# Hybrid trunk: convolution, two gated feed-forward layers, banded attention, final norm

A Trainium2 kernel in Tile, and a series of changes to it. Each change is traced through the code, then its result is given.

The kernel keeps a 512-token, 1024-wide residual in `h` and takes it through a convolution block, a feed-forward layer, banded attention with sinks and relative bias, a second feed-forward layer and a final norm. Most weights arrive by `load` into `raw` tiles and are split into high and low F32R parts, so that one product becomes `w` high times `x` high and low plus `w` low times `x` high. The second feed-forward layer computes 2 x 2 block products with seven multiplications each (`SEVEN`), which accumulate in PSUM chains named x, y, z and w. TensorE fills PSUM tiles that come from `one_of` or from `rooms`; VectorE and ScalarE read them out into SBUF, and GpSimd multiplies gate by up. Pools hand out slots, the dependencies between tiles order the engines, and `tc.issue_after` adds order on one engine.

## The inputs

The reference program's inputs, by name, type and shape:

~~~text
x: float32 [1, 512, 1024]
norm_mix: float32 [2, 1024]
norm_ffn: float32 [2, 1024]
conv_w_pw1: float32 [1, 1024, 2048]
conv_b_pw1: float32 [1, 2048]
conv_w_dw: float32 [1, 31, 1024]
conv_b_dw: float32 [1, 1024]
conv_ln_g: float32 [1, 1024]
conv_ln_b: float32 [1, 1024]
conv_w_pw2: float32 [1, 1024, 1024]
conv_b_pw2: float32 [1, 1024]
norm_kv: float32 [1024]
w_kv: float32 [1024, 512]
w_q: float32 [1, 1024, 1024]
w_o: float32 [1, 1024, 1024]
sinks: float32 [1, 16]
rel_bias: float32 [32, 16]
ffn_w_up: float32 [2, 1024, 5632]
ffn_w_down: float32 [2, 2816, 1024]
norm_final: float32 [1024]
~~~

## The kernel

This version passes the check below. Parts that the changes do not touch are left out, as marked.

~~~python
from contextlib import ExitStack, nullcontext
from itertools import chain
import numpy as np
import concourse.bass as bass
import concourse.tile as tile
from concourse import mybir
from concourse.masks import make_identity
from concourse._compat import with_exitstack
F32 = mybir.dt.float32
F32R = mybir.dt.float32r
AF = mybir.ActivationFunctionType
ALU = mybir.AluOpType
PSUM = bass.MemoryType.PSUM
DRAM = bass.MemoryType.DRAM
P = 128
D = 1024
S = 512
FF = 2816
KT = D // P
FT = FF // P
TAPS = 31
PAD = TAPS - 1
NH = 16
HD = 64
NBLK = S // P
BAND = 2 * P
NBUCKET = 32
EPS = 1e-6
NEG = -1e30
N_WARM = 6
# ... lines 31 to 33 left out
FIRST = [(4, "A11"), (3, "A12"), (4, "A12"), (5, "A11"), (8, "A12"), (5, "A12"),
         (6, "A11"), (7, "A11"), (9, "A12"), (6, "A12"), (10, "A12"), (7, "A12")]
N_MID = 2
LAST = FT // 2 - 1
TWO = [(p, a) for a in ("A11", "A12", "S4", "S1") for p in range(2)]
TWO += [(0, "S2"), (1, "S2"), (0, "S3"), (0, "A22"), (1, "S3"), (1, "A22")]
DUO = [(0, "A11"), (1, "A11"), (0, "S1"), (0, "S2"), (1, "S2"), (0, "S4"), (0, "S3"), (1, "S3"), (0, "A12"), (0, "A22"),
       (1, "S1"), (1, "A22"), (1, "A12"), (1, "S4")]
SEVEN = ("A11 B11", "S1 T1", "S2 T2", "A12 B21", "S3 T3", "S4 B22", "A22 T4")
LOWS = ((0, 2, 4), (6, 8))
N_POOL = ((13, 13, 12, 12), (17, 15, 15, 15))
Q_HEADS = [g * 8 + s * 4 + j for g in range(2) for j in range(4) for s in range(2)]
HEAD_COLS = np.concatenate([np.arange(h * HD, (h + 1) * HD) for h in Q_HEADS])
PARAM_COLS = {}
# ... lines 48 to 52 left out
NPARAM = _c
def ups(pair):
    return [("up", 0, pair, half, which) for half in range(2) for which in range(2)]
SUMS = {"S1": ("A21", "A22"), "S2": ("A11", "S1"), "S3": ("A21", "A11"), "S4": ("A12", "S2")}
def blocks_of(kind, pair):
# ... lines 58 to 112 left out
PLAN = chunk_plan()
NATIVE = {i for i in range(PLAN.index(("up", 0, 1, 0, 0)))}
UNITS = [c[:2] for c in PLAN if is_block(c) and c[2] == "S1"]
EARLY = (0, sum(u[0] == "up0" for u in UNITS), 9)
BLOCKS = [u + (f"A{a}",) for a in (11, 12, 21, 22) for u in UNITS]
CHUNKS = [("pw1", w * KT + ct) for ct in range(1, KT) for w in range(2)] + [
    c for c in dict.fromkeys(PLAN) if not is_block(c)] + BLOCKS
CHUNK_AT = {c: i for i, c in enumerate(CHUNKS)}
# ... lines 121 to 179 left out
def hybrid_trunk(ctx: ExitStack, tc: tile.TileContext, xT, W, prm_in, wdw_in, sinks, relb, onehot, fin, lead, out):
    nc = tc.nc
    cpool = ctx.enter_context(tc.tile_pool(name="const", bufs=1))
    quads = ctx.enter_context(tc.tile_pool(name="quads", bufs=11))
    wpool = ctx.enter_context(tc.tile_pool(name="wts", bufs=4))
    tmp = ctx.enter_context(tc.tile_pool(name="tmp", bufs=5))
    small = ctx.enter_context(tc.tile_pool(name="small", bufs=4))
    dpool = ctx.enter_context(tc.tile_pool(name="dram", bufs=1, space=DRAM))
    ctr = [0]
    def uid(s):
        ctr[0] += 1
        return f"{s}{ctr[0]}"
    room, stay = ExitStack(), ExitStack()
    ctx.enter_context(room)
    ctx.enter_context(stay)
    psum_at = [room.enter_context(tc.tile_pool(name="ps8", bufs=8, space=PSUM))]
    last_bank, rooms, spare, turn, alone = [], [], [], [0], [0]
    def one_of(pool):
        return pool.tile([P, 512], F32, tag="bank", name=uid("bank"))
    def bank():
        if spare:
            spare.append(spare.pop(0))
            return rooms[spare[-1]][:, 0].rearrange("p a s -> p (a s)") if spare[-1] is not None else one_of(last_bank[0])
        turn[0] = (turn[0] + alone[0]) % 8
        return one_of(last_bank[0] if turn[0] == 7 else psum_at[0])
    def three_rooms():
        stay.close()
        psum_at[0] = stay.enter_context(tc.tile_pool(name="rooms", bufs=1, space=PSUM))
        rooms[:] = [psum_at[0].tile([P, 2, 2, 256], F32, tag=f"room{n}", name=uid("rooms")) for n in range(3)]
    def quad(dt=F32R):
        return quads.tile([P, 4, 512], dt, tag="quad", name=uid("quad"))
    def temp():
        return tmp.tile([P, 512], F32, tag="tmp", name=uid("tmp"))
# ... lines 213 to 216 left out
    DMA_AHEAD, SPLIT_AHEAD = 9, 3
    lo_engine = [nc.vector]
    biased = [None]
    latest, additions, paced = [], [], [False]
    summed, added, preparing, share, loaded, pooled, withheld = {}, set(), [iter(())], [0, 0], [], [None], []
    def is_sum(c):
        return is_block(c) and c[2][0] == "S"
    def chunk(c, name=None):
        if name is not None:
            c = c[:2] + (name,)
        if not is_sum(c):
            return W[CHUNK_AT[c]]
        assert c in added
        return summed[c]
    def load(upto):
        while stream["dma"] < min(len(PLAN), upto):
            i = stream["dma"]
            r = wpool.tile([P, 1024], F32, tag="raw", name=uid("raw"), bufs=6)
# ... lines 235 to 240 left out
    def copy_sums(name, lo, hi):
        i = CHUNK_AT[UNITS[lo] + (SUMS[name][0],)]
        t = dpool.tile([P, hi - lo, 1024], F32, tag=uid("sum"), name=uid("sum"))
# ... lines 244 to 246 left out
    def prepare():
# ... lines 248 to 251 left out
        for n, c in enumerate(todo):
# ... lines 253 to 258 left out
            if paced[0]:
                tc.add_manual_dep(additions[-1], latest[1].name,
# ... lines 261 to 267 left out
    def advance():
# ... lines 269 to 275 left out
        while stream["split"] < min(len(PLAN), u + SPLIT_AHEAD):
# ... lines 277 to 281 left out
            hi = wpool.tile([P, 1024], F32R, tag="whi", name=uid("whi"))
            lo = wpool.tile([P, 1024], F32R, tag="wlo", name=uid("wlo"))
# ... lines 284 to 319 left out
    due = [0.0]
    def get(*key):
        advance()
        pace()
        due[0] += rate[0]
        tick(int(due[0]))
        due[0] -= int(due[0])
        i = stream["use"]
        assert PLAN[i] == key, (PLAN[i], key)
        stream["use"] += 1
        hi, lo = splits.pop(i)
        n = {"kv": 4, "up": 4, "q": 4}.get(key[0], 2)
        sh = dict(a=n)
        return tuple(w and w.rearrange("p (a b) -> p a b", **sh) for w in (hi, lo))
    stamp = [None]
    def mm3(out, w, x, start, stop, **kw):
        if w[1] is None:
            stamp[0] = nc.tensor.matmul(out, w[0], x, start=start, stop=stop).ins
            return
        nc.tensor.matmul(out, w[0], x[0], start=start, stop=False, **kw)
        nc.tensor.matmul(out, w[0], x[1], start=False, stop=False, **kw)
        stamp[0] = nc.tensor.matmul(out, w[1], x[0], start=False, stop=stop, **kw).ins
    class Act:
        def __init__(self, n, w=512):
            self.per = 2048 // w
            self.q = [tuple(quads.tile([P, self.per, w], F32R, tag="quad", name=uid("quad")) for _ in range(2))
                      for _ in range(-(-n // self.per))]
# ... lines 347 to 349 left out
    class Pairs:
        def __init__(self, n, w=512):
            self.per = 1024 // w
            self.q = [quads.tile([P, self.per, 2, w], F32R, tag="quad", name=uid("quad")) for _ in range(-(-n // self.per))]
        def both(self, i):
            return self.q[i // self.per][:, i % self.per]
        def __getitem__(self, i):
            b = self.both(i)
            return b[:, 0, :], b[:, 1, :]
    def mm2(out, w, x, e, start, stop):
        return nc.tensor.matmul(*((out[:, 0, :], w[1], x[:, 0, :]) if e else (out, w[0], x)), start=start, stop=stop).ins
    ALL = slice(0, S)
    HALF = (slice(0, 256), slice(256, 512))
    hT = cpool.tile([P, KT, S], F32, tag="h", name="h")
    h = [hT[:, i, :] for i in range(KT)]
    prm = cpool.tile([P, NPARAM], F32, tag="prm", name="prm")
    wdw = cpool.tile([P, KT, TAPS], F32, tag="wdw", name="wdw")
    w1 = [None] + [quads.tile([P, 2, KT, P], F32, tag="quad", name=uid("w1")) for _ in range(1, KT)]
    both = [wpool.tile([P, 1024], F32, tag="raw", name=uid("both"), bufs=6) for _ in range(KT // 2)]
    x_first = [both[k // 2][:, k % 2 * 512:k % 2 * 512 + 256] for k in range(KT)]
    def w1_of(ct, w, k):
        if ct:
            return w1[ct][:, w, k, :]
        c = k % 2 * 512 + 256 + w * P
        return both[k // 2][:, c:c + P]
    def load_x(tok):
        for i in range(0, KT, 2):
# ... lines 377 to 385 left out
    warm = small.tile([P, 4], F32, tag="warm", name="warm")
# ... lines 387 to 395 left out
    ones_c = cpool.tile([P, 1], F32, tag="ones_c", name="ones_c")
    nc.gpsimd.memset(ones_c, 1.0)
    ones_b = cpool.tile([P, 2], mybir.dt.bfloat16, tag="ones_b", name="ones_b")
    nc.gpsimd.memset(ones_b, 1.0)
    ones_b = ones_b[:, 0:1]
    ones_m = cpool.tile([P, P], F32, tag="ones_m", name="ones_m")
# ... lines 402 to 405 left out
    ident = cpool.tile([P, P], F32, tag="ident", name="ident")
    make_identity(nc, ident)
    mean_m = cpool.tile([P, P], F32, tag="mean_m", name="mean_m")
    nc.gpsimd.memset(mean_m, 1.0 / D)
    mhalf = cpool.tile([P, 4], F32, tag="mhalf", name="mhalf")
# ... lines 411 to 414 left out
    class Rms:
        def __init__(self, bc, tok=ALL, eng=nc.gpsimd):
            self.acc = None
            self.bc, self.tok, self.w = bc, tok, tok.stop - tok.start
            self.eng = eng
            self.stage, self.pinned = 0, False
# ... lines 421 to 430 left out
        def step1(self):
# ... lines 432 to 438 left out
            ms = small.tile([P, 4], F32, tag="ms", name=uid("ms"))
            mean = nc.vector.tensor_scalar(ms[:, 0:n], st[:, 0:n], 1.0 / D, EPS, op0=ALU.mult, op1=ALU.add).ins
            self.rs = small.tile([P, 4], F32, tag="rs", name=uid("rs"))
# ... lines 442 to 453 left out
            return mm.ins
        def step2(self):
            self.step1()
            if self.stage == 2:
# ... lines 458 to 466 left out
    def new_bc():
        return tmp.tile([P, 512], F32, tag="rsbc", name=uid("rsbc"), bufs=2)
    def split_scaled(dst, src, g):
        nc.scalar.mul(dst[0], src, g)
        return nc.vector.scalar_tensor_tensor(dst[1], src, g, f32(dst[0]), op0=ALU.mult, op1=ALU.subtract)
    def split(dst, src, negative=False):
        if negative:
            nc.scalar.mul(dst[0], src, -1.0)
            nc.vector.scalar_tensor_tensor(dst[1], src, -1.0, f32(dst[0]), op0=ALU.mult, op1=ALU.subtract)
            return
        nc.scalar.copy(dst[0], src)
        nc.vector.tensor_sub(dst[1], src, f32(dst[0]))
    def cut(pair, tok):
        return pair[0][:, tok], pair[1][:, tok]
    def accs(w):
        if w == 512:
            return [bank() for _ in range(4)]
        return [b[:, e * w:(e + 1) * w] for b in (bank(), bank()) for e in range(2)]
    def opens(m, w):
        return w == 512 or m % 2 == 0
    def closes(m, w):
        return w == 512 or m % 2 == 1
# ... lines 489 to 510 left out
    def let_go():
        b, rs_bc, into = held.pop(0)
        nc.vector.tensor_mul(b, b, rs_bc)
        nc.vector.tensor_add(into, b, into)
    def ffn_part(layer, part, xg, tok, rms, on_h=None, twin=False, plain=None, mid=None):
        lo, hi = HALVES0[part]
        hid = ffn_up(layer, lo, hi, xg, tok, rms, twin, plain)
# ... lines 518 to 541 left out
    def ffn_up(layer, lo, hi, xg, tok, rms, twin=False, plain=None):
        w = tok.stop - tok.start
        hid = (Pairs if twin else Act)(2 * (hi - lo), w)
        def evac(pair, banks):
# ... lines 546 to 573 left out
            for m in range(2):
                t1, t2 = temp()[:, 0:w], temp()[:, 0:w]
                nc.vector.tensor_mul(t1, banks[m], rs_bc)
                nc.scalar.activation(t1, t1, AF.Silu)
                nc.vector.tensor_mul(t2, banks[2 + m], rs_bc)
                pool_op(nc.gpsimd.tensor_mul(t2, t1, t2))
                split(hid[2 * (pair - lo) + m], t2)
        pending, turn = [], None
        for pair in range(lo, hi):
            if twin:
                full = banks = [bank().rearrange("p (a s) -> p a s", a=2) for _ in range(4)]
            elif w == 256:
                full = [bank(), bank()]
                banks = [b[:, e * w:(e + 1) * w] for b in full for e in range(2)]
            else:
                full = banks = accs(w)
            for half in range(2):
                for which in range(2):
                    whi, wlo = get("up", layer, pair, half, which)
                    order = [(k, m) for k in range(4) for m in range(2)]
                    if half == 1:
                        order = [(k, m) for m in range(2) for k in range(4)]
                    if twin:
                        for e, m, k in wide_narrow(which, half == 0):
                            sl = slice(m * P, (m + 1) * P)
                            with tc.issue_after(turn) if turn and which + m else nullcontext():
                                mm2(banks[which * 2 + m], (whi[:, k, sl], wlo[:, k, sl]), xg.both(half * 4 + k)[:, :, tok],
                                    e, half == 0 and k == 0 and not e, half == 1 and k == 3 and e != which)
                        order = ()
                    for k, m in order:
                        sl = slice(m * P, (m + 1) * P)
                        x = plain[:, half * 4 + k, :] if wlo is None else cut(xg[half * 4 + k], tok)
                        mm3(banks[which * 2 + m], (whi[:, k, sl], wlo and wlo[:, k, sl]), x,
                            half == 0 and k == 0 and opens(m, w), half == 1 and k == 3 and closes(m, w))
                    if twin and half == 0 and which == 1 or pending and half + which == 0:
                        turn = rms.step1()
                    if half == 1 and which == 0:
                        for p in pending:
                            evac(*p)
                        pending = []
            turn = None
            if pair == lo and not twin:
                pending.append((pair, full))
            else:
                evac(pair, full)
        return hid
    class Next:
        def __init__(self, gains, x=None, bc=None, tok=ALL, eng=nc.gpsimd, plain=None):
            self.gains, self.tok, self.eng, self.plain = gains, tok, eng, plain
            self.x, self.rms = x, None
            self.bc = bc
        def on_h(self, i):
            if self.x is None:
                self.x = {self.gains[0]: Act(KT)}
            if self.rms is None:
# ... lines 629 to 642 left out
    class Rows:
        def __init__(self, gain, pool):
            self.gain, self.pool = gain, pool
            self.rms = Rms(new_bc(), ALL, nc.vector)
            self.x = [quads.tile([P, 4, 2, 256], F32R, tag="quad", name=uid("x"))]
            self.x += [quads.tile([P, 2, 2, 2, 256], F32R, tag="quad", name=uid("x")) for _ in range(2)]
            self.block = {"B11": [self.x[0][:, k] for k in range(4)]}
            for s in range(2):
                self.block[f"B2{s + 1}"] = [self.x[1 + k // 2][:, k % 2, s] for k in range(4)]
# ... lines 652 to 658 left out
        def sums(self, t1):
            f = [quad(F32) for _ in range(2)]
            for i in range(KT):
                with tc.issue_after(self.rms.squared):
                    nc.scalar.mul(f[i // 4][:, i % 4, :], h[i], col(self.gain, i))
            b11, b12, b21, b22 = (x[:, :, s] for x in f for s in HALF)
            yield
            for name, t, f, a, b in (("T1", t1, nc.vector.tensor_sub, b11, b12), ("T2", b11, nc.vector.tensor_add, b22, t1),
                                     ("T3", b12, nc.vector.tensor_sub, b22, b12), ("T4", b21, nc.vector.tensor_sub, b11, b21)):
                with tc.issue_after(latest[1]):
                    f(t, a, b)
                yield
                both = quads.tile([P, 4, 2, 256], F32R, tag="quad", name=uid("rows"))
                self.block[name] = [both[:, k] for k in range(4)]
                split([both[:, :, e] for e in range(2)], t, name == "T2")
                yield
    class Gates:
        def __init__(self, rows, at):
            self.rows, self.at = rows, at
        def __getitem__(self, k):
            _, m, s = k
            up, gate = self.at
            return self.rows[:, up:gate + 1:gate - up, m, s, :]
        def part(self, m, which):
            return self.rows[:, self.at[1 - which], m]
    PARTNER = dict(n.split() for n in SEVEN)
    def product(key, block, r, opens, between=None, after=None):
        w = [x.rearrange("p (a k c) -> p a k c", a=2, k=4) for x in get_seven(*key)]
        for which in range(2):
            if which and between is not None:
                between()
            for k in range(4):
                with tc.issue_after(after) if after else nullcontext():
                    x = [b[k] for b in block] if len(block) == 2 else [block[k][:, e] for e in range(2)]
                    mm3(r[:, which], [v[:, which, k, :] for v in w], x,
                        opens and which == 0 and k == 0, which == 1 and k == 3, skip_group_check=True)
                after = None
    turned = [False]
    def wide_narrow(narrow_first, opens):
        wide, narrow = ([(e, b, k) for b in range(2) for k in range(4)] for e in range(2))
        if not narrow_first:
            return wide + narrow
        heads = wide[0::4] if opens else []
        return heads + narrow + [x for x in wide if x not in heads]
    def product2(key, block, r, opens):
        w = [x.rearrange("p (a k c) -> p a k c", a=2, k=4) for x in get_seven(*key)]
        for e, which, k in wide_narrow(turned[0], opens):
            to, x = (r[:, which, 0, :], block[k][:, 0, :]) if e else (r[:, which], block[k])
            stamp[0] = nc.tensor.matmul(to, w[e][:, which, k, :], x, start=opens and not e and k == 0,
                                        stop=k == 3 and e != turned[0], skip_group_check=True).ins
        turned[0] = not turned[0]
    def new_chain(pool=None):
        return (one_of(pool) if pool else bank()).rearrange("p (a s) -> p a s", a=2)
    class SevenPair:
        def __init__(self, kind, pair, rows, c, early=None, apart=False, at=None):
            self.kind, self.pair, self.rows, self.c, self.early, self.apart = kind, pair, rows, c, early or {}, apart
            self.p1 = self.early.get("A11")
            self.chains, self.at, self.begun = {}, at or {}, set()
        def take(self, a, after=None):
            c11, c12, c21, c22 = (self.c[:, m, s] for m in range(2) for s in range(2))
            chain = "w" if self.apart and a == "S4" else CHAINS[a][0]
            first = chain not in self.chains
            if first:
                at = self.at.get(chain)
                self.chains[chain] = new_chain(at) if at in (None, *last_bank) else rooms[at][:, 0]
            r = self.chains[chain]
            product((self.kind, self.pair, a), self.rows.block[PARTNER[a]], r, first, after=after)
            if a == "A11":
                if "A12" in self.early:
                    nc.vector.tensor_add(c11, r, self.early["A12"])
                else:
                    nc.scalar.copy(c11, r)
            elif a == "S1" and self.p1 is not None:
                nc.scalar.copy(c11, self.early["A12"])
                nc.vector.scalar_tensor_tensor(c22, r, -1.0, self.p1, op0=ALU.mult, op1=ALU.subtract)
            elif a == "S1":
                nc.scalar.mul(c22, r, -1.0)
                if self.apart:
                    nc.vector.tensor_add(c12, r, c12)
            elif a == "S2" and self.p1 is not None:
                nc.vector.tensor_add(c12, r, self.p1)
            elif a == "S2" and self.apart:
                nc.vector.tensor_add(c12, r, c12)
            elif a == "S2":
                nc.scalar.copy(c12, r)
            elif a == "A12":
                nc.vector.tensor_add(c11, r, c11)
            elif a == "S3":
                nc.vector.tensor_sub(c22, c22, r)
            elif a == "S4" and self.apart:
                nc.scalar.copy(c12, r)
            elif a == "S4":
                nc.vector.tensor_add(c12, r, c12)
            elif a == "A22" and self.p1 is not None:
                nc.vector.scalar_tensor_tensor(c21, r, -1.0, self.p1, op0=ALU.mult, op1=ALU.subtract)
            elif a == "A22":
                nc.scalar.mul(c21, r, -1.0)
        def take2(self, a):
            g, s = CHAINS[a][1:]
            c, chain = self.c[:, g, s], CHAINS[a][0]
            first = chain not in self.chains
            if first:
                self.chains[chain] = rooms[self.at[chain]]
            r = self.chains[chain]
            product2((self.kind, self.pair, a), self.rows.block[PARTNER[a]], r, first)
            main, rest = (r[:, :, e, :] for e in range(2))
            add = nc.vector.tensor_sub if g else nc.vector.tensor_add
            if (g, s) in self.begun:
                add(c, c, rest)
            elif g:
                nc.scalar.mul(c, rest, -1.0)
            else:
                nc.scalar.copy(c, rest)
            self.begun.add((g, s))
            add(c, c, main)
        def gates(self):
            c = self.c
            rs_bc = self.rows.rms.step2().rearrange("p (s q) -> p s q", s=2)
            for m in range(2):
                gate, up = (c.part(m, e) if self.kind == "up" else c[:, m, :, e, :] for e in range(2))
                nc.vector.tensor_mul(gate, gate, rs_bc)
                nc.scalar.activation(gate, gate, AF.Silu)
                if self.kind == "up0":
                    nc.vector.tensor_mul(up, up, rs_bc)
                pool_op(nc.gpsimd.tensor_mul(gate, gate, up))
            return c
    CHAINS = {"A11": ("x", 0, 0), "S1": ("z", 1, 1), "S2": ("x", 0, 1), "A12": ("y", 0, 0), "S3": ("x", 1, 1),
# ... lines 786 to 788 left out
    class Low:
        NAMES = [n.split() for n in SEVEN]
        def __init__(self, pairs, kept):
            self.pairs, self.n, self.forms = pairs, len(pairs) * 2, {}
            self.blocks = {f"B{m + 1}{s + 1}": kept[:, :, m, s, :] for m in range(2) for s in range(2)}
            b11, b12, b21, b22 = self.blocks.values()
            self.after = {"B11": [("T1", b11, nc.gpsimd.tensor_sub, b11, b12)],
                          "T1": [("T2", b11, nc.gpsimd.tensor_add, b22, b11), ("T3", b12, nc.gpsimd.tensor_sub, b22, b12)],
                          "T2": [("T4", b11, nc.gpsimd.tensor_sub, b11, b21)]}
            for i in range(2):
                self.form(i)
        def form(self, i):
# ... lines 801 to 803 left out
            self.forms[b] = hi, lo = [quads.tile([P, 8, 256], F32R, tag="quad", name=uid("form")) for _ in range(2)]
            step = 2 if i < 2 else self.n
            for u in (slice(u, u + step) for u in range(0, self.n, step)):
                split((hi[:, u], lo[:, u]), self.blocks[b][:, u], b == "T2")
                for t, out, f, x, y in self.after.get(b, ()):
                    pool_op(f(out[:, u], x[:, u], y[:, u]))
                    self.blocks[t] = out
        def run(self, rs, at):
            chains = {}
            for i, (a, b) in enumerate(self.NAMES):
                chain, g, s = CHAINS[a]
                first = chain not in chains
                if first:
                    chains[chain] = rooms[at[chain]].rearrange("p a b s -> p a (b s)")
                for u, pair in enumerate(self.pairs):
                    whi, wlo = get_seven("low", pair, a)
                    if u == 0 and i:
                        self.form(i + 1)
                    for t in range(2):
                        out = chains[chain][:, t]
                        for e in range(2):
                            xh, xl = (f[:, 2 * u + e, t * P:(t + 1) * P] for f in self.forms[b])
                            ws = slice(e * 512, (e + 1) * 512)
                            for j, (x, w) in enumerate(((xh, whi), (xh, wlo), (xl, whi))):
                                with tc.issue_after(stamp[0]):
                                    stamp[0] = nc.tensor.matmul(
                                        out, x, w[:, ws], start=first and u == 0 and e == 0 and j == 0,
                                        stop=u == len(self.pairs) - 1 and e == 1 and j == 2, skip_group_check=True).ins
                for t in range(2):
                    to, scale = rows_of(g, 2 * s + t), (rs[1] if g else rs[0])[:, 2 * s + t:2 * s + t + 1]
                    src = chains[chain][:, t].rearrange("p (i c) -> p i c", i=4)
                    nc.vector.scalar_tensor_tensor(to, src, scale, to, op0=ALU.mult, op1=ALU.add)
# ... lines 836 to 838 left out
    inv_s = cpool.tile([P, P], F32, tag="inv_s", name="inv_s")
    nc.gpsimd.memset(inv_s, -1.0 / 256)
    W2 = 256
    N_RAW = 2
    N_EARLY = (8, 4, 5, 3)
# ... lines 844 to 847 left out
    rms1 = Rms(None, HALF[1])
    def norm_x(rms, tok, pb=None):
        pb = rms.spread() if pb is None else pb
        for i in range(KT):
# ... lines 852 to 856 left out
    keep = kept.enter_context(tc.tile_pool(name="keep", bufs=4))
    with tc.tile_pool(name="conv", bufs=2) as cv:
        a_pad = [cv.tile([P, PAD + S], F32, tag=f"apad{ct}", name=uid("apad"), bufs=1) for ct in range(KT)]
        for a in a_pad:
            nc.gpsimd.memset(a[:, 0:PAD], 0.0)
        class Pw1:
            def __init__(self, hf, ct, x=None, mid=None, turn=False, mids=()):
                tok = HALF[hf]
                self.ct, self.tok = ct, tok
                self.pb = bank()
                self.last = []
                if turn:
                    for k in range(KT):
                        for w in range(2):
                            mm = nc.tensor.matmul(self.pb[:, w * W2:(w + 1) * W2], w1_of(ct, w, k), x[k],
                                                  start=k == 0 and w == 0, stop=k == KT - 1 and w == 1)
                    self.last = [mm.ins, mm.ins]
                    return
                for w in range(2):
                    with tc.issue_after(mid()) if w and mid else nullcontext():
                        for k in range(KT):
                            after = None
                            if mids and k == KT // 2:
                                with tc.issue_after(mm.ins):
                                    after = mids[w]()
                            with tc.issue_after(after) if after else nullcontext():
                                mm = nc.tensor.matmul(self.pb[:, w * W2:(w + 1) * W2], w1_of(ct, w, k),
                                                      x[k] if x else xg[k][:, tok], start=k == 0, stop=k == KT - 1)
                    self.last.append(mm.ins)
# ... lines 886 to 896 left out
        class Half:
            def __init__(self, hf, after=()):
                self.hf, self.after, self.last = hf, after, ()
                self.y = quads.tile([P, KT, W2], F32, tag="quad", name=uid("y"))
                self.shift = None
                self.st = None
                self.n_steps = sum(TAPS - n + 1 for n in N_POOL[hf]) + KT + 10
            def taps(self, ct, c):
# ... lines 905 to 911 left out
                for i in range(nd):
                    while pi * nd < n_pool * (i + 1):
                        j = nd + pi
                        pr = cv.tile([P, W2], F32, tag="pr", name=uid("pr"), bufs=8)
# ... lines 916 to 945 left out
            def squares(self, p):
                self.sq = []
                for ct in (2 * p, 2 * p + 1):
# ... lines 949 to 951 left out
                    sq = cv.tile([P, W2], F32, tag="sq", name=uid("sq"), bufs=2)
                    nc.scalar.square(sq, yt)
                    self.sq.append(sq)
            def adds(self, p):
                yy = cv.tile([P, W2], F32, tag="yy", name=uid("yy"), bufs=1)
# ... lines 957 to 959 left out
            def sums(self, p):
                if self.st is None:
                    self.st = bank()
                if self.hf and p < KT // 2 - 1:
                    for f, t in enumerate(self.added):
                        mm = nc.tensor.matmul(self.st[:, f * W2:(f + 1) * W2], ones_m, t,
                                              start=p == 0 and f == 0, stop=False)
                    return mm.ins
                for e in range(2):
                    ct = 2 * p + e
                    for f, t in enumerate((self.y[:, ct, :], self.sq[e])):
                        mm = nc.tensor.matmul(self.st[:, f * W2:(f + 1) * W2], ones_m, t,
                                              start=ct == 0 and f == 0, stop=ct == KT - 1 and f == 1)
                return mm.ins
            def scales_a(self):
# ... lines 975 to 979 left out
                mv = small.tile([P, 2], F32, tag="mv", name=uid("mv"))
                nc.vector.tensor_scalar(mv, pt[:, 0:2], 1.0 / D, None, op0=ALU.mult)
                m2 = small.tile([P, 2], F32, tag="m2", name=uid("m2"))
                nc.vector.tensor_mul(m2, pt[:, 0:2], mv)
                nc.vector.tensor_sub(pt[:, 4:6], pt[:, 2:4], m2)
                var = small.tile([P, 2], F32, tag="var", name=uid("var"))
                self.varied = nc.vector.tensor_scalar(var, pt[:, 4:6], 1.0 / D, EPS, op0=ALU.mult, op1=ALU.add).ins
                self.mv, self.var = mv, var
            def scales_b(self):
                mv, var = self.mv, self.var
                rr = small.tile([P, 2], F32, tag="rr", name=uid("rr"))
# ... lines 991 to 999 left out
            def rows(self, split_z):
# ... lines 1001 to 1004 left out
                else:
                    zz = quads.tile([P, KT, W2], F32, tag="quad", name=uid("z"))
# ... lines 1007 to 1015 left out
            def background(self):
# ... lines 1017 to 1043 left out
                yield from self.rows(True)
        def pw2(z, nxt):
            for g in range(2):
                banks = accs(W2)
# ... lines 1048 to 1053 left out
        sk = cpool.tile([P, NH], F32, tag="sk", name="sk")
        lhs = cv.tile([NBUCKET + 1, NH], F32, tag="lhs", name="lhs", bufs=1)
        oh = cv.tile([NBUCKET + 1, 3 * P], F32, tag="oh", name="oh", bufs=1)
        fs = cv.tile([NH, 3 * P], F32, tag="fs", name="fs", bufs=1)
        fd = dpool.tile([P, NH, 3 * P], F32, tag="fd", name="fd")
# ... lines 1059 to 1146 left out
        plain = quads.tile([P, KT, W2], F32, tag="quad", name=uid("plain"))
# ... lines 1148 to 1162 left out
        def mid():
            room = [q[:, n, :] for q in (quad(F32), quad(F32)) for n in range(4)]
            room[4:4] = [keep.tile([P, 512], F32, tag="c11", name=uid("c11")) for _ in range(4)]
# ... lines 1166 to 1176 left out
    def read_bias(gp, jp):
        bias[gp, jp] = at.tile([P, 4, BAND], F32, tag="bias", name=uid("bias"), bufs=3)
# ... lines 1179 to 1184 left out
    class Rows0:
        rms = None
        def __init__(self, x, h0_, h1_):
            self.f = h0_, h1_
            self.block = {f"B{j + 1}{s + 1}": [[x[j * 4 + k][e][:, HALF[s]] for k in range(4)] for e in range(2)]
                          for j in range(2) for s in range(2)}
        def step2(self):
            return bc0
        def sums(self):
            for i in range(KT):
                with tc.issue_after(n1.rms.turned), tc.issue_after(latest[0]):
                    nc.scalar.mul(self.f[1][:, i, :], h[i][:, HALF[1]], col("ffn0", i))
                yield
            b11, b12, b21, b22 = (f[:, j * 4:j * 4 + 4] for j in range(2) for f in self.f)
            t1 = wpool.tile([P, 4, 256], F32, tag="raw", name=uid("t1"), bufs=6)
            for n, (name, t, f, a, b) in enumerate((
                    ("T1", t1, nc.vector.tensor_sub, b11, b12), ("T2", b11, nc.vector.tensor_add, b22, t1),
                    ("T3", b12, nc.vector.tensor_sub, b22, b12), ("T4", b21, nc.vector.tensor_sub, b11, b21))):
                with tc.issue_after(latest[1]):
                    f(t, a, b)
                yield
                if n == 3:
                    self.block[name] = self.block["B12"]
                    for q in range(2):
                        room = x0["ffn0"].q[q][:, :, :, HALF[1]]
                        split([room[:, :, e] for e in range(2)], t[:, 2 * q:2 * q + 2])
                    yield
                    return
                both = z0.tile([P, 2, 4, 256], F32R, tag="z0", name=uid("rows"), bufs=4)
                self.block[name] = [[both[:, e, k] for k in range(4)] for e in range(2)]
                split([both[:, e] for e in range(2)], t, name == "T2")
                yield
    part2 = ExitStack()
    z0 = part2.enter_context(tc.tile_pool(name="part2", bufs=4))
    plain1 = z0.tile([P, KT, W2], F32, tag="z0", name=uid("plain1"), bufs=4)
# ... lines 1220 to 1230 left out
    for group in GROUPS0:
# ... lines 1232 to 1235 left out
        for n, (pair, a) in enumerate(part2_products(group)):
            if pair not in open_pairs:
                if pair % 2:
                    c = quads.tile([P, 2, 2, 2, 256], F32, tag="quad", name=uid("up"))
                else:
                    c = z0.tile([P, 2, 2, 2, 256], F32, tag="z0", name=uid("up"), bufs=4)
# ... lines 1242 to 1258 left out
        if last:
# ... lines 1260 to 1262 left out
            at = attn.enter_context(tc.tile_pool(name="attn", bufs=2))
# ... lines 1264 to 1272 left out
    if True:
# ... lines 1274 to 1279 left out
        kq = quads.tile([P, 2, 512], F32, tag="quad", name="kq")
        vq = quads.tile([P, 4, 2, 2, HD], F32, tag="quad", name=uid("vq"))
# ... lines 1282 to 1310 left out
        def query(gp, jp, on_step=None):
            qs[gp, jp] = None
            banks = [bank() for _ in range(2)]
            for half in range(2):
# ... lines 1315 to 1318 left out
                for n, (k, m) in enumerate(order):
                    sl = slice(m * P, (m + 1) * P)
                    mm3(banks[m], (whi[:, k, sl], wlo[:, k, sl]), xq[half * 4 + k], half == 0 and k == 0, half == 1 and k == 3)
                    if n % 4 == 3:
                        if half == 1:
                            if m == 0:
                                qs[gp, jp] = quads.tile([P, 2, 512], F32, tag="quad", name=uid("qs"))
# ... lines 1326 to 1329 left out
        def pair(gp, jp, n0):
# ... lines 1331 to 1338 left out
            for _ in units:
                sc = at.tile([P, 4, 1 + BAND], F32, tag="sc", name=uid("sc"), bufs=4)
                nc.gpsimd.tensor_copy(sc[:, :, 0].rearrange("p (g e) -> p g e", g=2), sinks4)
                scs.append(sc)
                m4s.append(small.tile([P, 4], F32, tag="m4", name=uid("m4")))
# ... lines 1344 to 1361 left out
            for (n, k0, nk), sc, m4 in zip(units, scs, m4s):
                w = nk * P
                sm = small.tile([P, 4], F32, tag="sm", name=uid("sm"))
# ... lines 1365 to 1374 left out
            for (n, k0, nk), sc in zip(units, scs):
                for kb_ in range(nk):
# ... lines 1377 to 1380 left out
                    pr = at.tile([P, 512], F32, tag="prt", name=uid("prt"), bufs=4)
# ... lines 1382 to 1395 left out
            if n0 == 0:
                os_[gp, jp] = quad()
            qt = slice(n0 * P, (n0 + 2) * P)
            src = po.rearrange("p u (j q) -> p j u q", j=2)
            hi, lo = (os_[gp, jp][:, 2 * a:2 * a + 2, qt].rearrange("p j (u q) -> p j u q", u=2) for a in range(2))
# ... lines 1401 to 1413 left out
                pass
        xq = x["mix1"]
        query(0, 0)
        room.close()
        last_bank.append(room.enter_context(tc.tile_pool(name="ps1", bufs=1, space=PSUM)))
        psum_at[0] = stay.enter_context(tc.tile_pool(name="ps7", bufs=7, space=PSUM))
        turn[0], alone[0] = 7, 1
        pipe = pipeline()
        def step():
            next(pipe, None)
# ... lines 1424 to 1427 left out
        for part in range(2):
            for g in range(2):
                def heads_of(kt):
                    return tuple(os_[part, kt // 2][:, 2 * a + kt % 2, :] for a in range(2))
                if part == 0:
                    ws = [get("o", kp, g) for kp in range(2)]
                    banks = {}
                    for m0, kp in ((0, 0), (0, 1), (2, 0), (2, 1)) if g else ((0, 0), (2, 0), (0, 1), (2, 1)):
                        order = [(k, m) for k in range(2) for m in (m0, m0 + 1)]
                        if kp:
                            order = [(k, m) for m in (m0, m0 + 1) for k in range(2)]
                        for k, m in order:
                            if m not in banks:
                                banks[m] = bank()
                            mm3(banks[m], [w[:, k, m * P:(m + 1) * P] for w in ws[kp]], heads_of(2 * kp + k),
                                kp == 0 and k == 0, kp == 1 and k == 1)
# ... lines 1444 to 1450 left out
                for m in range(4):
                    i = g * 4 + m
                    nc.vector.tensor_add(h[i], banks[m], h[i])
                    nxt.on_h(i)
            if part == 0:
                drain(pipe)
                attn.close()
                seven = ExitStack()
                pool7 = seven.enter_context(tc.tile_pool(name="seven", bufs=2))
                nxt = Rows("ffn1", pool7)
    flips = iter([(t, g) for t in range(NBLK) for g in range(2)])
    def flip():
        t, g = next(flips)
        b = bank()
        for i in range(4):
            nc.tensor.transpose(b[:, i * P:(i + 1) * P], h[g * 4 + i][:, t * P:(t + 1) * P], ident)
        nc.scalar.copy(rows_of(g, t), b.rearrange("p (i c) -> p i c", i=4))
    share[0] = 1 / 4
    kept = pool7.tile([P, 10, 2, 2, 256], F32, tag="kept", name=uid("kept"), bufs=1)
    def place(pair, temp):
        return Gates(kept, (temp, pair + 4 if pair < 6 else pair - 4))
    turn[0] = alone[0] = 0
    two = [SevenPair("up", p, nxt, place(p, p), apart=True, at=dict(x=last_bank[0]) if p else None) for p in range(2)]
    steps = nxt.sums(kept[:, 9].rearrange("p m s q -> p (m s) q"))
    for n, (p, a) in enumerate(TWO):
        two[p].take(a)
        if n == 3:
            nxt.rms.step1()
        for _ in range((1, 2)[n in (2, 3, 4, 5)]):
            next(steps, None)
        if n == 8:
            nxt.rms.step2()
        if 4 <= n < 12:
            flip()
        if a == "A22":
            two[p].gates()
    three_rooms()
    def duo(pair, temp, x, z):
        sevens = [SevenPair("up", pair + e, nxt, place(pair + e, temp + e), at=dict(x=x[e], z=z, y=(z, x[0])[e])) for e in range(2)]
        for n, (e, a) in enumerate(DUO):
            sevens[e].take2(a)
            if n in (9, 13):
                sevens[e].gates()
    duo(2, 2, (0, 1), 2)
    duo(4, 0, (1, 0), 2)
    duo(6, 0, (0, 1), 2)
    signed = nxt.rms.rs, cpool.tile([P, 4], F32, tag="nrs", name="nrs")
    nc.vector.tensor_scalar(signed[1], signed[0], -1.0, None, op0=ALU.mult)
    Low(LOWS[0], kept[:, 4:10]).run(signed, dict(x=1, z=0, y=2))
    duo(8, 0, (2, 0), 1)
    solo = SevenPair("up", LAST, nxt, Gates(kept, (6, 7)), at=dict(x=last_bank[0], z=2, y=0))
    for i, n in enumerate(SEVEN):
        solo.take(n.split()[0])
        if i == 1:
            low = Low(LOWS[1], kept[:, 2:6])
    c = solo.gates()
    hid = quads.tile([P, 2, 2, 512], F32R, tag="quad", name=uid("hid"))
    for m in range(2):
        split([hid[:, e, m].rearrange("p (s q) -> p s q", s=2) for e in range(2)], c.part(m, 0))
    low.run(signed, dict(x=0, z=2, y=1))
    gain = quads.tile([P, 2, D], F32, tag="quad", name=uid("gain"))[:, 0]
    nc.sync.dma_start(gain, fin.to_broadcast([P, D]))
    spare[:] = [None, 1, 2, 0]
    whole = [get("down", 1, LAST, g) for g in range(2)]
    order = {}
    def then(eng, op):
        with tc.issue_after(order[eng]) if eng in order else nullcontext():
            order[eng] = op().ins
    blocks, ends = [], NBLK - 1
    def piece(b, g, i0, i1):
        room, ss, _ = blocks[b]
        cols, rs = slice(i0 * P, i1 * P), nxt.rms.rs[:, b:b + 1]
        whi, wlo = whole[g]
        acc = bank()[:, 0:(i1 - i0) * P]
        with tc.issue_after(order["t"]) if "t" in order else nullcontext():
            for k in range(2):
                xh, xl = (hid[:, e, k, b * P:(b + 1) * P] for e in range(2))
                for n, (x, w) in enumerate(((xh, whi), (xh, wlo), (xl, whi))):
                    mm = nc.tensor.matmul(acc, x, w[:, k, cols], start=k == 0 and n == 0, stop=k == 1 and n == 2)
        order["t"] = mm.ins
        v, s = room[:, g, cols], ss[:, g + i0 // 2:g + i0 // 2 + 1]
        then("v", lambda: nc.vector.scalar_tensor_tensor(
            v.rearrange("p (i c) -> p i c", c=P), acc.rearrange("p (i c) -> p i c", c=P), rs,
# ... lines 1534 to 1539 left out
    def power(b, n):
        blocks[b][2] = last = small.tile([P, 1], F32, tag="rs1", name=uid("rs1"))
# ... lines 1542 to 1555 left out
    for b in range(NBLK):
        blocks.append([quads.tile([P, 4, 512], F32, tag="quad", name=uid("room")),
                       small.tile([P, 8], F32, tag="ss", name=uid("ss")), None])
# ... lines 1559 to 1585 left out
def kernel(**inputs):
# ... lines 1587 to 1602 left out
    args = [nc.dram_tensor(n, a.shape, mybir.dt.from_np(a.dtype), kind="ExternalInput").ap()
            for n, a in arrays.items()]
    args.append(nc.dram_tensor("out_0_dram", (S, D), F32, kind="ExternalOutput").ap())
# ... lines 1606 to 1610 left out
~~~

## The check

Each version is built for the chip and then run in the instruction-level simulator with its race detector on. The run must end, and the outputs must be finite and agree with the reference within bounds. A version can fail by a data race (a PSUM bank conflict among them), a semaphore race, a deadlock, NaN or inf, wrong values, a read of memory that it has not written, or a refusal by the build. The simulator fills memory that was never written with NaN and refuses most reads of bytes that still belong to an earlier tile. Tile gives a tile its slot at its first write; tiles of one tag take their slots in the order in which the code first writes them, while other ready work may be reordered; a deadlock over slots is found when the kernel is built.

## Change 1, to the kernel above

This one passes the check and is taken as given; a later change starts from it.

~~~diff
--- before.py
+++ after.py
@@ -35,8 +35,7 @@
          (6, "A11"), (7, "A11"), (9, "A12"), (6, "A12"), (10, "A12"), (7, "A12")]
 N_MID = 2
 LAST = FT // 2 - 1
-TWO = [(p, a) for a in ("A11", "A12", "S4", "S1") for p in range(2)]
-TWO += [(0, "S2"), (1, "S2"), (0, "S3"), (0, "A22"), (1, "S3"), (1, "A22")]
+TWO = [(p, a) for a in ("A11", "A12", "S4", "S1", "S2", "S3", "A22") for p in range(2)]
 DUO = [(0, "A11"), (1, "A11"), (0, "S1"), (0, "S2"), (1, "S2"), (0, "S4"), (0, "S3"), (1, "S3"), (0, "A12"), (0, "A22"),
        (1, "S1"), (1, "A22"), (1, "A12"), (1, "S4")]
 SEVEN = ("A11 B11", "S1 T1", "S2 T2", "A12 B21", "S3 T3", "S4 B22", "A22 T4")
@@ -594,11 +593,12 @@
                     if half == 1:
                         order = [(k, m) for m in range(2) for k in range(4)]
                     if twin:
-                        for e, m, k in wide_narrow(which, half == 0):
-                            sl = slice(m * P, (m + 1) * P)
-                            with tc.issue_after(turn) if turn and which + m else nullcontext():
-                                mm2(banks[which * 2 + m], (whi[:, k, sl], wlo[:, k, sl]), xg.both(half * 4 + k)[:, :, tok],
-                                    e, half == 0 and k == 0 and not e, half == 1 and k == 3 and e != which)
+                        for m, e in ((m, e) for m in range(2) for e in ((0, 1), (1, 0))[half]):
+                            for k in range(4):
+                                sl = slice(m * P, (m + 1) * P)
+                                with tc.issue_after(turn) if turn and which + m else nullcontext():
+                                    mm2(banks[which * 2 + m], (whi[:, k, sl], wlo[:, k, sl]), xg.both(half * 4 + k)[:, :, tok],
+                                        e, half == 0 and k + e == 0, half == 1 and k == 3 and not e)
                         order = ()
                     for k, m in order:
                         sl = slice(m * P, (m + 1) * P)
@@ -693,20 +693,15 @@
                     mm3(r[:, which], [v[:, which, k, :] for v in w], x,
                         opens and which == 0 and k == 0, which == 1 and k == 3, skip_group_check=True)
                 after = None
-    turned = [False]
-    def wide_narrow(narrow_first, opens):
-        wide, narrow = ([(e, b, k) for b in range(2) for k in range(4)] for e in range(2))
-        if not narrow_first:
-            return wide + narrow
-        heads = wide[0::4] if opens else []
-        return heads + narrow + [x for x in wide if x not in heads]
     def product2(key, block, r, opens):
         w = [x.rearrange("p (a k c) -> p a k c", a=2, k=4) for x in get_seven(*key)]
-        for e, which, k in wide_narrow(turned[0], opens):
-            to, x = (r[:, which, 0, :], block[k][:, 0, :]) if e else (r[:, which], block[k])
-            stamp[0] = nc.tensor.matmul(to, w[e][:, which, k, :], x, start=opens and not e and k == 0,
-                                        stop=k == 3 and e != turned[0], skip_group_check=True).ins
-        turned[0] = not turned[0]
+        for which in range(2):
+            for k in range(4):
+                nc.tensor.matmul(r[:, which], w[0][:, which, k, :], block[k], start=opens and k == 0, stop=False,
+                                 skip_group_check=True)
+            for k in range(4):
+                stamp[0] = nc.tensor.matmul(r[:, which, 0, :], w[1][:, which, k, :], block[k][:, 0, :], start=False, stop=k == 3,
+                                            skip_group_check=True).ins
     def new_chain(pool=None):
         return (one_of(pool) if pool else bank()).rearrange("p (a s) -> p a s", a=2)
     class SevenPair:
~~~

## Change 2, to the kernel above

~~~diff
--- before.py
+++ after.py
@@ -594,7 +594,8 @@
                     if half == 1:
                         order = [(k, m) for m in range(2) for k in range(4)]
                     if twin:
-                        for e, m, k in wide_narrow(which, half == 0):
+                        wide = ((0, 1), (1, 0))[which]
+                        for e, m, k in ((e, m, k) for e in wide for m in range(2) for k in range(4)):
                             sl = slice(m * P, (m + 1) * P)
                             with tc.issue_after(turn) if turn and which + m else nullcontext():
                                 mm2(banks[which * 2 + m], (whi[:, k, sl], wlo[:, k, sl]), xg.both(half * 4 + k)[:, :, tok],
~~~

The change replaces the `wide_narrow` order in the twin branch of `ffn_up` by one that runs all wide matmuls first for `which` 0 and all narrow ones first for `which` 1. Two things are to be checked: whether in each of `banks` the matmul with `start` precedes every matmul whose sum must be kept, and whether `stop` falls on the last matmul into each bank.

Entries 0 and 1 of `banks` belong to `which` 0, entries 2 and 3 to `which` 1, each a fresh tile from `bank()`. For `which` 0, `wide` is (0, 1), and the matmul with `start` opens its bank. For `which` 1 it is (1, 0) in both halves. In half 0 the first matmul into `banks[2]` is therefore `e` 1, `k` 0. `mm2` sends it to `out[:, 0, :]` with `start` false, since `start` needs `not e`.

By the PSUM page of the Trainium skill, a matmul without the start flag adds where a written-bit is set. The bits in this slot come from its earlier tile, so the add reads bytes that still belong to that tile, and the simulator refuses it.

A second fault lies behind: the later wide `k` 0 overwrites all 512 columns, so the four narrow products of half 0 are lost in each of `banks[2]` and `banks[3]`, on a chip too. The refused read precedes that matmul. `stop`, with `e != which`, does fall last in every bank.

Verdict: it reads memory that it has not written, or goes out of bounds.

Result: the version read memory that it had not written, or went out of bounds.

~~~text
RuntimeError: Attempt to read data for psum tensor bank578_3162 (id: 69) accessed memory that's potentially conflicting with
  - bank501_2623 (line 198, id: 58)
~~~

## Change 3, on top of change 1

This one passes the check and is taken as given; later changes start from it.

~~~diff
--- before.py
+++ after.py
@@ -188,22 +188,22 @@
     def uid(s):
         ctr[0] += 1
         return f"{s}{ctr[0]}"
-    room, stay = ExitStack(), ExitStack()
+    two_banks = ctx.enter_context(tc.tile_pool(name="ps2", bufs=2, space=PSUM))
+    room = ExitStack()
     ctx.enter_context(room)
-    ctx.enter_context(stay)
-    psum_at = [room.enter_context(tc.tile_pool(name="ps8", bufs=8, space=PSUM))]
-    last_bank, rooms, spare, turn, alone = [], [], [], [0], [0]
+    psum_at = [room.enter_context(tc.tile_pool(name="ps6", bufs=6, space=PSUM))]
+    rooms, spare, turn, alone = [], [], [0], [1]
     def one_of(pool):
         return pool.tile([P, 512], F32, tag="bank", name=uid("bank"))
     def bank():
         if spare:
             spare.append(spare.pop(0))
-            return rooms[spare[-1]][:, 0].rearrange("p a s -> p (a s)") if spare[-1] is not None else one_of(last_bank[0])
-        turn[0] = (turn[0] + alone[0]) % 8
-        return one_of(last_bank[0] if turn[0] == 7 else psum_at[0])
+            return rooms[spare[-1]][:, 0].rearrange("p a s -> p (a s)") if spare[-1] is not None else one_of(two_banks)
+        turn[0] += alone[0]
+        return one_of(psum_at[0] if turn[0] % 4 != 3 else two_banks)
     def three_rooms():
-        stay.close()
-        psum_at[0] = stay.enter_context(tc.tile_pool(name="rooms", bufs=1, space=PSUM))
+        room.close()
+        psum_at[0] = room.enter_context(tc.tile_pool(name="rooms", bufs=1, space=PSUM))
         rooms[:] = [psum_at[0].tile([P, 2, 2, 256], F32, tag=f"room{n}", name=uid("rooms")) for n in range(3)]
     def quad(dt=F32R):
         return quads.tile([P, 4, 512], dt, tag="quad", name=uid("quad"))
@@ -355,8 +355,12 @@
         def __getitem__(self, i):
             b = self.both(i)
             return b[:, 0, :], b[:, 1, :]
-    def mm2(out, w, x, e, start, stop):
-        return nc.tensor.matmul(*((out[:, 0, :], w[1], x[:, 0, :]) if e else (out, w[0], x)), start=start, stop=stop).ins
+    def mm2(out, w, x, start, stop):
+        first, second = (w[0], x, out), (w[1], x[:, 0, :], out[:, 0, :])
+        if stop:
+            first, second = second, first
+        nc.tensor.matmul(first[2], first[0], first[1], start=start, stop=False)
+        nc.tensor.matmul(second[2], second[0], second[1], start=False, stop=stop)
     ALL = slice(0, S)
     HALF = (slice(0, 256), slice(256, 512))
     hT = cpool.tile([P, KT, S], F32, tag="h", name="h")
@@ -592,16 +596,13 @@
                     order = [(k, m) for k in range(4) for m in range(2)]
                     if half == 1:
                         order = [(k, m) for m in range(2) for k in range(4)]
-                    if twin:
-                        for m, e in ((m, e) for m in range(2) for e in ((0, 1), (1, 0))[half]):
-                            for k in range(4):
-                                sl = slice(m * P, (m + 1) * P)
-                                with tc.issue_after(turn) if turn and which + m else nullcontext():
-                                    mm2(banks[which * 2 + m], (whi[:, k, sl], wlo[:, k, sl]), xg.both(half * 4 + k)[:, :, tok],
-                                        e, half == 0 and k + e == 0, half == 1 and k == 3 and not e)
-                        order = ()
                     for k, m in order:
                         sl = slice(m * P, (m + 1) * P)
+                        if twin:
+                            with tc.issue_after(turn) if turn and which + m else nullcontext():
+                                mm2(banks[which * 2 + m], (whi[:, k, sl], wlo[:, k, sl]), xg.both(half * 4 + k)[:, :, tok],
+                                    half == 0 and k == 0, half == 1 and k == 3)
+                            continue
                         x = plain[:, half * 4 + k, :] if wlo is None else cut(xg[half * 4 + k], tok)
                         mm3(banks[which * 2 + m], (whi[:, k, sl], wlo and wlo[:, k, sl]), x,
                             half == 0 and k == 0 and opens(m, w), half == 1 and k == 3 and closes(m, w))
@@ -699,7 +700,6 @@
             for k in range(4):
                 nc.tensor.matmul(r[:, which], w[0][:, which, k, :], block[k], start=opens and k == 0, stop=False,
                                  skip_group_check=True)
-            for k in range(4):
                 stamp[0] = nc.tensor.matmul(r[:, which, 0, :], w[1][:, which, k, :], block[k][:, 0, :], start=False, stop=k == 3,
                                             skip_group_check=True).ins
     def new_chain(pool=None):
@@ -715,7 +715,7 @@
             first = chain not in self.chains
             if first:
                 at = self.at.get(chain)
-                self.chains[chain] = new_chain(at) if at in (None, *last_bank) else rooms[at][:, 0]
+                self.chains[chain] = new_chain(at) if at in (None, two_banks) else rooms[at][:, 0]
             r = self.chains[chain]
             product((self.kind, self.pair, a), self.rows.block[PARTNER[a]], r, first, after=after)
             if a == "A11":
@@ -1409,10 +1409,6 @@
                 pass
         xq = x["mix1"]
         query(0, 0)
-        room.close()
-        last_bank.append(room.enter_context(tc.tile_pool(name="ps1", bufs=1, space=PSUM)))
-        psum_at[0] = stay.enter_context(tc.tile_pool(name="ps7", bufs=7, space=PSUM))
-        turn[0], alone[0] = 7, 1
         pipe = pipeline()
         def step():
             next(pipe, None)
@@ -1464,8 +1460,8 @@
     kept = pool7.tile([P, 10, 2, 2, 256], F32, tag="kept", name=uid("kept"), bufs=1)
     def place(pair, temp):
         return Gates(kept, (temp, pair + 4 if pair < 6 else pair - 4))
-    turn[0] = alone[0] = 0
-    two = [SevenPair("up", p, nxt, place(p, p), apart=True, at=dict(x=last_bank[0]) if p else None) for p in range(2)]
+    turn[0], alone[0] = 0, 0
+    two = [SevenPair("up", p, nxt, place(p, p), apart=True, at=dict(x=two_banks)) for p in range(2)]
     steps = nxt.sums(kept[:, 9].rearrange("p m s q -> p (m s) q"))
     for n, (p, a) in enumerate(TWO):
         two[p].take(a)
@@ -1493,7 +1489,7 @@
     nc.vector.tensor_scalar(signed[1], signed[0], -1.0, None, op0=ALU.mult)
     Low(LOWS[0], kept[:, 4:10]).run(signed, dict(x=1, z=0, y=2))
     duo(8, 0, (2, 0), 1)
-    solo = SevenPair("up", LAST, nxt, Gates(kept, (6, 7)), at=dict(x=last_bank[0], z=2, y=0))
+    solo = SevenPair("up", LAST, nxt, Gates(kept, (6, 7)), at=dict(x=two_banks, z=two_banks, y=0))
     for i, n in enumerate(SEVEN):
         solo.take(n.split()[0])
         if i == 1:
@@ -1505,7 +1501,7 @@
     low.run(signed, dict(x=0, z=2, y=1))
     gain = quads.tile([P, 2, D], F32, tag="quad", name=uid("gain"))[:, 0]
     nc.sync.dma_start(gain, fin.to_broadcast([P, D]))
-    spare[:] = [None, 1, 2, 0]
+    spare[:] = [None, None, 1, 2, 0]
     whole = [get("down", 1, LAST, g) for g in range(2)]
     order = {}
     def then(eng, op):
~~~

## Change 4, on top of change 3

~~~diff
--- before.py
+++ after.py
@@ -188,23 +188,22 @@
     def uid(s):
         ctr[0] += 1
         return f"{s}{ctr[0]}"
-    two_banks = ctx.enter_context(tc.tile_pool(name="ps2", bufs=2, space=PSUM))
     room = ExitStack()
     ctx.enter_context(room)
-    psum_at = [room.enter_context(tc.tile_pool(name="ps6", bufs=6, space=PSUM))]
-    rooms, spare, turn, alone = [], [], [0], [1]
-    def one_of(pool):
-        return pool.tile([P, 512], F32, tag="bank", name=uid("bank"))
+    ps = [room.enter_context(tc.tile_pool(name="ps", bufs=8, space=PSUM))]
+    rooms, spare = [], []
     def bank():
-        if spare:
-            spare.append(spare.pop(0))
-            return rooms[spare[-1]][:, 0].rearrange("p a s -> p (a s)") if spare[-1] is not None else one_of(two_banks)
-        turn[0] += alone[0]
-        return one_of(psum_at[0] if turn[0] % 4 != 3 else two_banks)
-    def three_rooms():
+        if rooms:
+            n = spare.pop(0)
+            spare.append(n)
+            return half_room(n).rearrange("p a s -> p (a s)")
+        return ps[0].tile([P, 512], F32, tag="bank", name=uid("bank"))
+    def half_room(n):
+        return rooms[n // 2][:, n % 2]
+    def four_rooms():
         room.close()
-        psum_at[0] = room.enter_context(tc.tile_pool(name="rooms", bufs=1, space=PSUM))
-        rooms[:] = [psum_at[0].tile([P, 2, 2, 256], F32, tag=f"room{n}", name=uid("rooms")) for n in range(3)]
+        ps[0] = room.enter_context(tc.tile_pool(name="rooms", bufs=1, space=PSUM))
+        rooms[:] = [ps[0].tile([P, 2, 2, 256], F32, tag=f"room{n}", name=uid("rooms")) for n in (0, 2, 1, 3)]
     def quad(dt=F32R):
         return quads.tile([P, 4, 512], dt, tag="quad", name=uid("quad"))
     def temp():
@@ -702,20 +701,19 @@
                                  skip_group_check=True)
                 stamp[0] = nc.tensor.matmul(r[:, which, 0, :], w[1][:, which, k, :], block[k][:, 0, :], start=False, stop=k == 3,
                                             skip_group_check=True).ins
-    def new_chain(pool=None):
-        return (one_of(pool) if pool else bank()).rearrange("p (a s) -> p a s", a=2)
+    def new_chain():
+        return bank().rearrange("p (a s) -> p a s", a=2)
     class SevenPair:
         def __init__(self, kind, pair, rows, c, early=None, apart=False, at=None):
             self.kind, self.pair, self.rows, self.c, self.early, self.apart = kind, pair, rows, c, early or {}, apart
             self.p1 = self.early.get("A11")
-            self.chains, self.at, self.begun = {}, at or {}, set()
+            self.chains, self.at, self.begun = {}, at, set()
         def take(self, a, after=None):
             c11, c12, c21, c22 = (self.c[:, m, s] for m in range(2) for s in range(2))
             chain = "w" if self.apart and a == "S4" else CHAINS[a][0]
             first = chain not in self.chains
             if first:
-                at = self.at.get(chain)
-                self.chains[chain] = new_chain(at) if at in (None, two_banks) else rooms[at][:, 0]
+                self.chains[chain] = half_room(self.at[chain]) if self.at else new_chain()
             r = self.chains[chain]
             product((self.kind, self.pair, a), self.rows.block[PARTNER[a]], r, first, after=after)
             if a == "A11":
@@ -1460,8 +1458,7 @@
     kept = pool7.tile([P, 10, 2, 2, 256], F32, tag="kept", name=uid("kept"), bufs=1)
     def place(pair, temp):
         return Gates(kept, (temp, pair + 4 if pair < 6 else pair - 4))
-    turn[0], alone[0] = 0, 0
-    two = [SevenPair("up", p, nxt, place(p, p), apart=True, at=dict(x=two_banks)) for p in range(2)]
+    two = [SevenPair("up", p, nxt, place(p, p), apart=True) for p in range(2)]
     steps = nxt.sums(kept[:, 9].rearrange("p m s q -> p (m s) q"))
     for n, (p, a) in enumerate(TWO):
         two[p].take(a)
@@ -1475,21 +1472,21 @@
             flip()
         if a == "A22":
             two[p].gates()
-    three_rooms()
-    def duo(pair, temp, x, z):
-        sevens = [SevenPair("up", pair + e, nxt, place(pair + e, temp + e), at=dict(x=x[e], z=z, y=(z, x[0])[e])) for e in range(2)]
+    four_rooms()
+    def duo(pair, temp, x, z, y):
+        sevens = [SevenPair("up", pair + e, nxt, place(pair + e, temp + e), at=dict(x=x[e], z=z, y=y)) for e in range(2)]
         for n, (e, a) in enumerate(DUO):
             sevens[e].take2(a)
             if n in (9, 13):
                 sevens[e].gates()
-    duo(2, 2, (0, 1), 2)
-    duo(4, 0, (1, 0), 2)
-    duo(6, 0, (0, 1), 2)
+    duo(2, 2, (2, 1), 3, 0)
+    duo(4, 0, (2, 1), 0, 3)
+    duo(6, 0, (2, 1), 3, 0)
     signed = nxt.rms.rs, cpool.tile([P, 4], F32, tag="nrs", name="nrs")
     nc.vector.tensor_scalar(signed[1], signed[0], -1.0, None, op0=ALU.mult)
-    Low(LOWS[0], kept[:, 4:10]).run(signed, dict(x=1, z=0, y=2))
-    duo(8, 0, (2, 0), 1)
-    solo = SevenPair("up", LAST, nxt, Gates(kept, (6, 7)), at=dict(x=two_banks, z=two_banks, y=0))
+    Low(LOWS[0], kept[:, 4:10]).run(signed, dict(x=2, z=1, y=0))
+    duo(8, 0, (3, 0), 1, 2)
+    solo = SevenPair("up", LAST, nxt, Gates(kept, (6, 7)), at=dict(x=6, z=0, y=2))
     for i, n in enumerate(SEVEN):
         solo.take(n.split()[0])
         if i == 1:
@@ -1498,10 +1495,10 @@
     hid = quads.tile([P, 2, 2, 512], F32R, tag="quad", name=uid("hid"))
     for m in range(2):
         split([hid[:, e, m].rearrange("p (s q) -> p s q", s=2) for e in range(2)], c.part(m, 0))
-    low.run(signed, dict(x=0, z=2, y=1))
+    low.run(signed, dict(x=2, z=1, y=0))
     gain = quads.tile([P, 2, D], F32, tag="quad", name=uid("gain"))[:, 0]
     nc.sync.dma_start(gain, fin.to_broadcast([P, D]))
-    spare[:] = [None, None, 1, 2, 0]
+    spare[:] = [6, 2, 0, 4]
     whole = [get("down", 1, LAST, g) for g in range(2)]
     order = {}
     def then(eng, op):
~~~

The change merges the PSUM pools into one of eight banks, later replaced by four two-bank rooms addressed whole or through `half_room`. Two things are to be checked: whether chains open at the same time in `duo`, `solo` and `low.run` occupy different banks of `rooms`, and whether `bank` is never called between `four_rooms` and the filling of `spare`.

A room is 2 x 2 x 256 fp32, two banks, so four rooms fill all eight. In `duo(2, 2, (2, 1), 3, 0)` the x chains have rooms 2 and 1, while both pairs name room 3 for z and room 0 for y. `DUO` finishes its pair 0 at n 9. Until then pair 1 runs A11, S2 and S3, all on x, and it first opens z at n 10, so each shared room has one owner at a time. `duo(8, 0, (3, 0), 1, 2)` also names four rooms. `solo` takes halves 6, 0 and 2, in rooms 3, 0 and 1; `low.run`, coded after its last product, takes rooms 2, 1 and 0.

In the version it starts from, three rooms and `two_banks` occupy eight banks. A `bank()` call before `spare` was filled would have asked the rooms pool for a ninth, so that stretch holds none. The diff adds none: `solo` goes through `half_room`, and `step2` stays at n 8. Before `four_rooms()`, tiles that fit six slots and two also fit eight if the order in which the code first writes them never holds more than eight at once; in `TWO` only the two x chains outlive their own `take`.

Verdict: it passes the check.

Result: the version passed the check.

## Change 5, on top of change 3

~~~diff
--- before.py
+++ after.py
@@ -188,23 +188,22 @@
     def uid(s):
         ctr[0] += 1
         return f"{s}{ctr[0]}"
-    two_banks = ctx.enter_context(tc.tile_pool(name="ps2", bufs=2, space=PSUM))
     room = ExitStack()
     ctx.enter_context(room)
-    psum_at = [room.enter_context(tc.tile_pool(name="ps6", bufs=6, space=PSUM))]
-    rooms, spare, turn, alone = [], [], [0], [1]
-    def one_of(pool):
-        return pool.tile([P, 512], F32, tag="bank", name=uid("bank"))
+    ps = [room.enter_context(tc.tile_pool(name="ps", bufs=8, space=PSUM))]
+    rooms, spare = [], []
     def bank():
-        if spare:
-            spare.append(spare.pop(0))
-            return rooms[spare[-1]][:, 0].rearrange("p a s -> p (a s)") if spare[-1] is not None else one_of(two_banks)
-        turn[0] += alone[0]
-        return one_of(psum_at[0] if turn[0] % 4 != 3 else two_banks)
-    def three_rooms():
+        if rooms:
+            n = spare.pop(0)
+            spare.append(n)
+            return half_room(n).rearrange("p a s -> p (a s)")
+        return ps[0].tile([P, 512], F32, tag="bank", name=uid("bank"))
+    def half_room(n):
+        return rooms[n // 2][:, n % 2]
+    def four_rooms():
         room.close()
-        psum_at[0] = room.enter_context(tc.tile_pool(name="rooms", bufs=1, space=PSUM))
-        rooms[:] = [psum_at[0].tile([P, 2, 2, 256], F32, tag=f"room{n}", name=uid("rooms")) for n in range(3)]
+        ps[0] = room.enter_context(tc.tile_pool(name="rooms", bufs=1, space=PSUM))
+        rooms[:] = [ps[0].tile([P, 2, 2, 256], F32, tag=f"room{n}", name=uid("rooms")) for n in (0, 2, 1, 3)]
     def quad(dt=F32R):
         return quads.tile([P, 4, 512], dt, tag="quad", name=uid("quad"))
     def temp():
@@ -702,8 +701,8 @@
                                  skip_group_check=True)
                 stamp[0] = nc.tensor.matmul(r[:, which, 0, :], w[1][:, which, k, :], block[k][:, 0, :], start=False, stop=k == 3,
                                             skip_group_check=True).ins
-    def new_chain(pool=None):
-        return (one_of(pool) if pool else bank()).rearrange("p (a s) -> p a s", a=2)
+    def new_chain():
+        return bank().rearrange("p (a s) -> p a s", a=2)
     class SevenPair:
         def __init__(self, kind, pair, rows, c, early=None, apart=False, at=None):
             self.kind, self.pair, self.rows, self.c, self.early, self.apart = kind, pair, rows, c, early or {}, apart
@@ -714,8 +713,7 @@
             chain = "w" if self.apart and a == "S4" else CHAINS[a][0]
             first = chain not in self.chains
             if first:
-                at = self.at.get(chain)
-                self.chains[chain] = new_chain(at) if at in (None, two_banks) else rooms[at][:, 0]
+                self.chains[chain] = half_room(self.at[chain]) if self.at else new_chain()
             r = self.chains[chain]
             product((self.kind, self.pair, a), self.rows.block[PARTNER[a]], r, first, after=after)
             if a == "A11":
@@ -1460,8 +1458,7 @@
     kept = pool7.tile([P, 10, 2, 2, 256], F32, tag="kept", name=uid("kept"), bufs=1)
     def place(pair, temp):
         return Gates(kept, (temp, pair + 4 if pair < 6 else pair - 4))
-    turn[0], alone[0] = 0, 0
-    two = [SevenPair("up", p, nxt, place(p, p), apart=True, at=dict(x=two_banks)) for p in range(2)]
+    two = [SevenPair("up", p, nxt, place(p, p), apart=True) for p in range(2)]
     steps = nxt.sums(kept[:, 9].rearrange("p m s q -> p (m s) q"))
     for n, (p, a) in enumerate(TWO):
         two[p].take(a)
@@ -1469,27 +1466,25 @@
             nxt.rms.step1()
         for _ in range((1, 2)[n in (2, 3, 4, 5)]):
             next(steps, None)
-        if n == 8:
-            nxt.rms.step2()
-        if 4 <= n < 12:
+        if n >= 6:
             flip()
         if a == "A22":
             two[p].gates()
-    three_rooms()
-    def duo(pair, temp, x, z):
-        sevens = [SevenPair("up", pair + e, nxt, place(pair + e, temp + e), at=dict(x=x[e], z=z, y=(z, x[0])[e])) for e in range(2)]
+    four_rooms()
+    def duo(pair, temp, x, z, y):
+        sevens = [SevenPair("up", pair + e, nxt, place(pair + e, temp + e), at=dict(x=x[e], z=z, y=y)) for e in range(2)]
         for n, (e, a) in enumerate(DUO):
             sevens[e].take2(a)
             if n in (9, 13):
                 sevens[e].gates()
-    duo(2, 2, (0, 1), 2)
-    duo(4, 0, (1, 0), 2)
-    duo(6, 0, (0, 1), 2)
+    duo(2, 2, (2, 1), 3, 0)
+    duo(4, 0, (2, 1), 0, 3)
+    duo(6, 0, (2, 1), 3, 0)
     signed = nxt.rms.rs, cpool.tile([P, 4], F32, tag="nrs", name="nrs")
     nc.vector.tensor_scalar(signed[1], signed[0], -1.0, None, op0=ALU.mult)
-    Low(LOWS[0], kept[:, 4:10]).run(signed, dict(x=1, z=0, y=2))
-    duo(8, 0, (2, 0), 1)
-    solo = SevenPair("up", LAST, nxt, Gates(kept, (6, 7)), at=dict(x=two_banks, z=two_banks, y=0))
+    Low(LOWS[0], kept[:, 4:10]).run(signed, dict(x=2, z=1, y=0))
+    duo(8, 0, (3, 0), 1, 2)
+    solo = SevenPair("up", LAST, nxt, Gates(kept, (6, 7)), at=dict(x=6, z=0, y=2))
     for i, n in enumerate(SEVEN):
         solo.take(n.split()[0])
         if i == 1:
@@ -1498,10 +1493,10 @@
     hid = quads.tile([P, 2, 2, 512], F32R, tag="quad", name=uid("hid"))
     for m in range(2):
         split([hid[:, e, m].rearrange("p (s q) -> p s q", s=2) for e in range(2)], c.part(m, 0))
-    low.run(signed, dict(x=0, z=2, y=1))
+    low.run(signed, dict(x=2, z=1, y=0))
     gain = quads.tile([P, 2, D], F32, tag="quad", name=uid("gain"))[:, 0]
     nc.sync.dma_start(gain, fin.to_broadcast([P, D]))
-    spare[:] = [None, None, 1, 2, 0]
+    spare[:] = [6, 2, 0, 4]
     whole = [get("down", 1, LAST, g) for g in range(2)]
     order = {}
     def then(eng, op):
~~~

The change uses one eight-bank PSUM pool and then four rooms, drops the explicit `nxt.rms.step2()` at `n == 8`, and moves the flips to `n >= 6`. Two things are to be checked: whether `step2`, now first reached in `gates`, can run there with its operands and slots available, and whether chains open at once in `duo`, `solo` and `low.run` occupy different banks of `rooms`.

`gates` sets `rs_bc = self.rows.rms.step2()`, first reached at n 12 with `(0, "A22")`. `step1` ran at n 3, and its `self.rs` is read again by `signed` and `piece`, so that tile is still held. At n 8 in the version it starts from, `step2` could draw only on the six slots of `ps6`. At n 12 `take` has read out pair 0's chains and only pair 1's x stays open, which leaves seven of eight; the flip's bank is freed by its own `nc.scalar.copy`. Flips run from n 6 to 13, eight calls for eight entries, all before `four_rooms()`. Later `gates` calls repeat `step2`, and in the version it starts from a repeat that drew a bank beside the rooms would have needed a ninth.

Each `duo` call names four different rooms, and pair 1 uses no room but its x before n 10, after pair 0's last product at n 9. `solo` holds one bank each of rooms 3, 0 and 1. Both `Low` runs use rooms 2, 1 and 0, one per chain.

Verdict: it passes the check.

Result: the version passed the check.
